# A change to a kernel

A Trainium2 kernel in raw Bass. Each change is traced through the code before it is run; then its result is given, and at the end why.

## The inputs

From the reference program:

~~~python
D_MODEL = 1024
BATCH = 1
SEQ = 256
DEPTH = 2
ATT_HEADS = 8
ATT_HEAD_DIM = 64
ATT_W = ATT_HEADS * ATT_HEAD_DIM
Q_BLOCK = 128
SSM_GROUP = 16
SSM_GROUPS = 16
SSM_W = SSM_GROUP * SSM_GROUPS
SSM_STATE = 64
DT_MIN = 1e-3
DT_MAX = 1e-1
CONV_W = 256
CONV_K = 31
N_BRANCH = 3
D_FF = 2816
N_EXPERTS = 8
TOP_K = 2
D_FF_EXPERT = 3584
N_DENSE = (DEPTH + 1) // 2
N_MOE = DEPTH // 2
EPS = 1e-6
Q_END = ATT_W
K_END = 2 * ATT_W
V_END = 3 * ATT_W
F_END = V_END + ATT_HEADS
U_END = F_END + SSM_W
C_END = U_END + 2 * CONV_W
N_IN = C_END + N_BRANCH * D_MODEL
SPLITS = [Q_END, K_END, V_END, F_END, U_END, C_END]
kernel_name = "gated_parallel_fox_s5_conformer_moe_trunk"
~~~

The reference program's inputs, by name, type and shape:

~~~text
x: float32 [1, 256, 1024]
g_mix: float32 [2, 1024]
w_in: float32 [2, 1024, 5384]
b_in: float32 [2, 5384]
ssm_a_re: float32 [2, 16, 64]
ssm_a_im: float32 [2, 16, 64]
ssm_log_dt: float32 [2, 16]
ssm_b_re: float32 [2, 16, 64, 16]
ssm_b_im: float32 [2, 16, 64, 16]
ssm_c_re: float32 [2, 16, 16, 64]
ssm_c_im: float32 [2, 16, 16, 64]
ssm_d: float32 [2, 16, 16]
ssm_w_glu: float32 [2, 256, 512]
conv_w: float32 [2, 31, 256]
conv_b: float32 [2, 256]
conv_ln_g: float32 [2, 256]
conv_ln_b: float32 [2, 256]
w_att_out: float32 [2, 512, 1024]
w_ssm_out: float32 [2, 256, 1024]
w_conv_out: float32 [2, 256, 1024]
w_o: float32 [2, 1024, 1024]
g_ffn: float32 [2, 1024]
ffn_w_gate: float32 [1, 1024, 2816]
ffn_w_up: float32 [1, 1024, 2816]
ffn_w_down: float32 [1, 2816, 1024]
moe_w_router: float32 [1, 1024, 8]
moe_b_router: float32 [1, 8]
moe_w_gate: float32 [1, 8, 1024, 3584]
moe_w_up: float32 [1, 8, 1024, 3584]
moe_w_down: float32 [1, 8, 3584, 1024]
g_final: float32 [1024]
~~~

## The kernel

This version passes the check below. Parts that the changes do not touch are left out, as marked.

~~~python
from contextlib import ExitStack
import concourse.bass as bass
from concourse import mybir
P = 128
F32 = mybir.dt.float32
U32 = mybir.dt.uint32
F32R = mybir.dt.float32r
ALU = mybir.AluOpType
ACT = mybir.ActivationFunctionType
AX_X = mybir.AxisListType.X
EPS = 1e-6
MASKED = -1e30
TWO_PI = 6.283185307179586
TWO_PI_A = 6.28125
TWO_PI_B = 0.0019340515136718750
TWO_PI_C = TWO_PI - TWO_PI_A - TWO_PI_B
ROUND_MAGIC = 12582912.0
UNIT = 2048
TRUNK_RING = 3
TRUNK_SPLIT = 2
UNIT_RING = 7
SPLIT_RING = 3
def hybrid_trunk(nc, t, out):
    DEPTH, D, N_IN = t["w_in"].shape
    T = t["x"].shape[1]
    KT, TT = D // P, T // P
    G, S, GH = t["ssm_b_re"].shape[1:]
    H = (N_IN - 3 * D - G * GH - 2 * t["conv_w"].shape[2]) // (3 * 64 + 1)
    DH = 64
    AW = H * DH
    V_AT, F_AT = 2 * AW, 3 * AW
    U_AT = F_AT + H
    C_AT = U_AT + G * GH
    CK, CW = t["conv_w"].shape[1:]
    G_AT = C_AT + 2 * CW
    DFF = t["ffn_w_gate"].shape[2]
    NE, _, DFE = t["moe_w_gate"].shape[1:]
    NJ = G * S // P
    HJ = NJ // 2
    PAD = CK - 1
    assert (D, T, AW, G * GH, CW, NJ) == (1024, 256, 512, 256, 256, 8) and DEPTH == 2
    ctx = ExitStack()
    with ctx:
        def sb(name, shape, dt=F32):
            handle = ctx.enter_context(nc.sbuf_tensor(name, shape, dt))
            size = 4
            for n in shape[1:]:
                size *= n
            address[name] = nc.sbuf_base - size
            return handle
        address = {}
        def over(name, shape, dt, where, at=0):
            return nc.alloc_sbuf_tensor_at(name, shape, dt, offset=address[where] + at)
        WEIGHTS = (TRUNK_RING + 2 * TRUNK_SPLIT) * UNIT
        arena = sb("arena", [P, WEIGHTS + KT * T + 48 * T])
        raw = arena[:, 0:TRUNK_RING * UNIT].rearrange("p (r n) -> p r n", n=UNIT)
        raw_hi = over("raw_hi", [P, TRUNK_SPLIT, UNIT], F32R, "arena", 4 * TRUNK_RING * UNIT)
        raw_lo = over("raw_lo", [P, TRUNK_SPLIT, UNIT], F32R, "arena", 4 * (TRUNK_RING + TRUNK_SPLIT) * UNIT)
        hT_hi = sb("hT_hi", [P, KT, T], F32R)
        hT_lo = over("hT_lo", [P, KT, T], F32R, "arena", 4 * WEIGHTS)
        assert UNIT_RING * UNIT == WEIGHTS
        at = WEIGHTS + KT * T
        MIX_ONLY = at
        gates = arena[:, at:at + 24 * T].rearrange("p (n t) -> p n t", t=T)
        at += 24 * T
        phase = arena[:, at:at + 2 * HJ * T].rearrange("p (c j t) -> p c j t", c=2, t=T)
        at += 2 * HJ * T
        state = arena[:, at:at + 2 * HJ * T].rearrange("p (c j t) -> p c j t", c=2, t=T)
        at += 2 * HJ * T
        rot_tmp = arena[:, at:at + 1024].rearrange("p (c j t) -> p c j t", c=2, t=T)
        at += 1024
        back_flat = arena[:, at:at + 1024]
        back_tmp = back_flat.rearrange("p (c j t) -> p c j t", c=2, t=T)
        at += 1024
# ... lines 75 to 119 left out
        before, ones_mat, slot_iota = acc_f[:, 0:P], acc_f[:, P:2 * P], acc_f[:, 2 * P:3 * P]
# ... lines 121 to 127 left out
        NROW = 30 + 12 + 8 + 8 + 8 + CK * CW // P
# ... lines 129 to 145 left out
        SC = DEPTH * NJ
# ... lines 147 to 166 left out
        bank = [ctx.enter_context(nc.psum_tensor(f"bank{i}", [P, 512], F32)) for i in range(8)]
        def halves(b):
            return bank[b][:, :].rearrange("p (a t) -> p a t", a=2)
        BI = 0
        QK = 30
        GM, GF = 42, 50
        SD, CB, LG, LB = 58, 60, 62, 64
        CWC = 66
        def sems(names):
            return {n: ctx.enter_context(nc.semaphore(n)) for n in names.split()}
        raw_full = [ctx.enter_context(nc.semaphore(f"raw_full{i}")) for i in range(TRUNK_RING)]
        unit_full = [ctx.enter_context(nc.semaphore(f"unit_full{i}")) for i in range(UNIT_RING)]
        rows_in = [ctx.enter_context(nc.semaphore(f"rows_in{l}")) for l in range(DEPTH)]
        g = sems("x_in states_in mats_in side_in gain_in final_in out_done "
                 "trunk_hi trunk_lo trunk_used pe_params act_params "
                 "pool_const pool_order dve_const dve_order act_order dve_theta act_trig dve_states "
                 "ffn_act_silu ffn_hidden ffn_act_hi ffn_lo acc_read "
# ... lines 184 to 187 left out
        PER = dict(pe_f=1, act_qk=12, dve_v=2, dve_fz=2, act_f=2, dve_f=9, dve_u=2, act_cg=2, dve_cv=2,
# ... lines 189 to 193 left out
        S_ = sems(" ".join(PER))
        loads, free_at, split_of, place_of = [], [], [], []
        def k_tiles(w):
            return w.rearrange("(k p) n -> p k n", p=P)
        def load(free, *parts):
            r, at, out_ = len(loads) % TRUNK_RING, 0, []
            for src in parts:
                k, n = src.shape[1:]
                out_.append((raw[:, r, at:at + k * n].rearrange("p (k n) -> p k n", n=n), src))
                at += k * n
            assert at <= UNIT
            loads.append(out_)
            if free is None:
                place_of.append(len(loads) - 1)
                free = (g["trunk_lo"], len(place_of))
                split_of.append(len(place_of) - 1)
            else:
                split_of.append(None)
            free_at.append(free)
        U_V, U_U, U_C, U_G, U_MIX = 4, 6, 7, 9, 21
        N_PAIR = DFF // (2 * P)
        dense = []
        for q in range(N_PAIR):
            dense += [("gate", q), ("up", q)] + ([("down", q - 1)] if q else [])
        dense += [("down", N_PAIR - 1)]
        split_at = {}
        plain_at = {}
        for l in range(DEPTH):
            split_at[l] = len(place_of)
            w = t["w_in"][l]
            for c in [*range(0, F_AT, 256), *range(U_AT, N_IN, 256)]:
                load(None, k_tiles(w[:, c:c + 256]))
            plain_at[l] = len(loads)
            load((S_["pe_glu"], l * PER["pe_glu"] + 2), k_tiles(t["ssm_w_glu"][l]))
            for i in range(4):
# ... lines 229 to 232 left out
                load((S_["pe_wo"], l * PER["pe_wo"] + i + 1), k_tiles(t["w_o"][l, 256 * i:256 * i + 256]))
            if l == 0:
                split_at["dense"] = len(place_of)
                for kind, q in dense:
                    w = t["ffn_w_" + kind][0]
                    c = slice(256 * q, 256 * q + 256)
                    load(None, k_tiles(w[c, :] if kind == "down" else w[:, c]))
        assert split_at["dense"] == split_at[0] + U_MIX
        def ahead(m):
            return min(m + TRUNK_SPLIT, split_at["dense"] - 1) if m < split_at["dense"] else m + TRUNK_SPLIT
        full_at, count = [], [0] * TRUNK_RING
        for n, parts in enumerate(loads):
            count[n % TRUNK_RING] += 16 * len(parts)
            full_at.append(count[n % TRUNK_RING])
        last_in = [max(n for n in range(len(loads)) if n % TRUNK_RING == r) for r in range(TRUNK_RING)]
        E_CH = DFE // 512
        units = []
        for c in range(E_CH + 1):
            if c < E_CH:
# ... lines 252 to 254 left out
        NU = len(units)
# ... lines 256 to 259 left out
        def _(sp):
            sp.dma_start(x_sb[:], t["x"][0].rearrange("(a p) d -> p a d", p=P)).then_inc(g["x_in"], 16)
            for n, parts in enumerate(loads):
                if n >= TRUNK_RING:
                    sp.wait_ge(*free_at[n - TRUNK_RING])
                for dst, src in parts:
                    sp.dma_start(dst, src).then_inc(raw_full[n % TRUNK_RING], 16)
            def expert_loads(e, v):
                for n, (kind, c, h) in enumerate(units):
# ... lines 269 to 276 left out
                    if n < UNIT_RING:
                        sp.wait_ge(*(free_at[last_in[r]] if r < TRUNK_RING else (g["trunk_used"], len(place_of))))
                    sp.wait_ge(g["split_lo"], v * NU + (n + 1))
                    sp.dma_start(dst, w.rearrange("o (k p) n -> p (o k) n", p=P)).then_inc(unit_full[r], 16)
# ... lines 281 to 290 left out
        def _(pool):
            done = [0]
            def link(ins):
                done[0] += 1
                ins.then_inc(g["pool_order"], 1)
                pool.wait_ge(g["pool_order"], done[0])
            def const(ins):
                ins.then_inc(g["pool_const"], 1)
# ... lines 299 to 326 left out
            def forget_weights(l):
                for at_ in (0, 32):
                    pool.dma_start(wf[:, :, at_:at_ + H], k_tiles(t["w_in"][l][:, F_AT:U_AT])).then_inc(g["side_in"], 16)
                    pool.dma_start(bf[at_:at_ + H, l:l + 1],
                                   t["b_in"][l, F_AT:U_AT].rearrange("(n o) -> n o", o=1)).then_inc(g["side_in"], 16)
            forget_weights(0)
            pool.dma_start(w_router[:], k_tiles(t["moe_w_router"][0])).then_inc(g["side_in"], 16)
            pool.dma_start(b_router[:], t["moe_b_router"][0].rearrange("(n o) -> n o", o=1)).then_inc(g["side_in"], 16)
            for l in range(DEPTH):
                if l:
                    pool.wait_ge(S_["pe_f"], l)
                    forget_weights(l)
                pool.wait_ge(g["dve_states"], 1)
                pool.wait_ge(g["mats_in"], 128)
                j0 = l * NJ
                f_re, f_im = (sm[:, k, j0:j0 + NJ].rearrange("p (j o) -> p j o", o=1).to_broadcast([P, NJ, GH])
                              for k in (10, 11))
                link(pool.tensor_tensor(b_bar[:, 0], b_raw[:, 0, l], f_re, ALU.mult))
                link(pool.tensor_tensor(b_tmp[:, 0], b_raw[:, 1, l], f_im, ALU.mult))
                link(pool.tensor_tensor(b_bar[:, 1], b_raw[:, 1, l], f_re, ALU.mult))
                link(pool.tensor_tensor(b_tmp[:, 1], b_raw[:, 0, l], f_im, ALU.mult))
                link(pool.tensor_tensor(b_bar[:, 0], b_bar[:, 0], b_tmp[:, 0], ALU.subtract))
                link(pool.tensor_tensor(b_bar[:, 1], b_bar[:, 1], b_tmp[:, 1], ALU.add))
                pool.wait_ge(S_["pe_tr"], 2 * l * PER["pe_tr"] + 4)
                for half in range(2):
# ... lines 352 to 393 left out
                    for q in range(2):
                        pair = 2 * half + q
                        pool.wait_ge(S_["dve_scan"], l * PER["dve_scan"] + pair + 1)
                        y_re, y_im = (state[:, c, 2 * q:2 * q + 2] for c in range(2))
                        c_, s_ = (phase[:, c, 2 * q:2 * q + 2] for c in range(2))
# ... lines 399 to 404 left out
                        pool.tensor_tensor(y_im, y_im, tb, ALU.add).then_inc(S_["pool_back"], 1)
                        pool.wait_ge(S_["pool_back"], l * PER["pool_back"] + pair + 1)
            pool.wait_ge(S_["dve_merge"], DEPTH * 4)
            link(pool.memset(acc_f[:, 0:2 * P], 1.0))
# ... lines 409 to 414 left out
        def _(act):
            for l in range(DEPTH):
                def row_load(at, src):
                    act.dma_start(rows[at:at + src.shape[0], l, :], src).then_inc(rows_in[l], 16)
# ... lines 419 to 435 left out
            def layer_params(l):
                act.wait_ge(g["pe_params"], (1, 3)[l])
                act.activation(cols[:, l], bank[7 - l][:, 0:NROW], ACT.Copy).then_inc(g["act_params"], 1)
            def state_functions():
                act.wait_ge(g["dve_theta"], 1)
                act.activation(sm[:, 0], sm[:, 0], ACT.Exp).then_inc(g["act_trig"], 1)
                act.wait_ge(g["dve_theta"], 2)
                act.activation(sm[:, 3], sm[:, 3], ACT.Exp).then_inc(g["act_trig"], 1)
                act.activation(sm[:, 4], sm[:, 4], ACT.Sin).then_inc(g["act_trig"], 1)
                act.activation(sm[:, 5], sm[:, 5], ACT.Sin).then_inc(g["act_trig"], 1)
            highs = [0]
            def high_until(last):
                while highs[0] <= min(last, len(place_of) - 1):
                    m = highs[0]
                    n = place_of[m]
                    act.wait_ge(raw_full[n % TRUNK_RING], full_at[n])
                    if m >= TRUNK_SPLIT:
                        act.wait_ge(g["trunk_used"], m - TRUNK_SPLIT + 1)
                    act.activation(raw_hi[:, m % TRUNK_SPLIT], raw[:, n % TRUNK_RING], ACT.Copy).then_inc(g["trunk_hi"], 1)
                    highs[0] += 1
            def used(m):
                high_until(ahead(m))
                act.wait_ge(g["trunk_used"], m + 1)
            def norm(m, gain):
                if m == 0:
# ... lines 461 to 483 left out
            def gate_sigmoids(l, first, last):
                for n in range(first, last):
                    used(split_at[l] + U_G + n)
                    for a in range(2):
                        i = 2 * n + a
                        act.activation(gates[:, i], halves(6 + n % 2)[:, a], ACT.Sigmoid,
                                       bias=cols[:, l, BI + 6 + i:BI + 7 + i]).then_inc(S_["act_gate"], 1)
            def mats(l, half):
                for n in range(4):
                    act.wait_ge(S_["pe_mats"], l * PER["pe_mats"] + 4 * half + n + 1)
                    if half and n < 2:
                        act.wait_ge(S_["pe_bu"], l * PER["pe_bu"] + 2)
                    if half and n >= 2:
                        act.wait_ge(S_["pe_y"], l * PER["pe_y"] + 1)
                    dst = (b_mat if n < 2 else c_mat)[:, n % 2].rearrange("p j n -> p (j n)")
                    act.activation(dst, bank[n][:, :], ACT.Copy).then_inc(S_["act_mats"], 1)
            def exps(l, grp):
                act.wait_ge(S_["dve_max"], l * PER["dve_max"] + grp + 1)
                if grp:
                    act.wait_ge(S_["pe_pt"], l * PER["pe_pt"] + 4)
                for h in range(4):
                    s = bank[h]
                    act.activation(probs[:, h, 0:P], s[:, 0:P], ACT.Exp, bias=att_max[:, 0, h:h + 1], scale=0.125,
                                   accum_out=att_sum[:, 0, h:h + 1]).then_inc(S_["act_exp"], 1)
                    act.activation(probs[:, h, P:384], s[:, P:384], ACT.Exp, bias=att_max[:, 1, h:h + 1], scale=0.125,
                                   accum_out=att_sum[:, 1, h:h + 1]).then_inc(S_["act_exp"], 1)
            def probs_out(l, grp):
                for h in range(4):
                    act.wait_ge(S_["pe_pt"], l * PER["pe_pt"] + 4 * grp + h + 1)
                    if grp:
                        act.wait_ge(S_["pe_att"], l * PER["pe_att"] + 2)
                    act.activation(probsT[:, h], bank[h][:, 0:384], ACT.Copy).then_inc(S_["act_pt"], 1)
            for l in range(DEPTH):
# ... lines 517 to 519 left out
                for b in range(4):
# ... lines 521 to 526 left out
                    for a in range(2):
# ... lines 528 to 532 left out
                        else:
                            if b == 2 and a == 0:
                                act.wait_ge(g["pool_const"], 4)
                            for o in range(2):
                                r = slice(64 * o, 64 * o + 64)
                                act.activation(k_pad[r, 2 * j + o], src[r], ACT.Identity,
                                               bias=cols[r, l, QK + 4 + j:QK + 5 + j]).then_inc(S_["act_qk"], 1)
                high_until(split_at[l] + U_U + 1)
                act.wait_ge(S_["dve_fz"], l * PER["dve_fz"] + 2)
                act.activation(fz[:, 1], fz[:, 1], ACT.Exp, scale=-1.0).then_inc(S_["act_f"], 1)
                act.wait_ge(S_["act_f"], l * PER["act_f"] + 1)
                act.activation(fz[:, 1], fz[:, 1], ACT.Ln, bias=1.0).then_inc(S_["act_f"], 1)
                used(split_at[l] + U_C + 1)
                for a in range(2):
                    act.activation(conv_sig[:, a], halves(5)[:, a], ACT.Sigmoid,
                                   bias=cols[:, l, BI + 4 + a:BI + 5 + a]).then_inc(S_["act_cg"], 1)
                mats(l, 0)
                exps(l, 0)
                gate_sigmoids(l, 0, 4)
                probs_out(l, 0)
                gate_sigmoids(l, 4, 6)
                mats(l, 1)
                exps(l, 1)
                gate_sigmoids(l, 6, 10)
                probs_out(l, 1)
                gate_sigmoids(l, 10, 12)
                act.wait_ge(S_["dve_z"], l * PER["dve_z"] + 2)
                act.activation(ssm_g[:], ssm_z[:], ACT.Gelu_apprx_tanh).then_inc(S_["act_gelu"], 1)
                act.wait_ge(S_["dve_ln"], l * PER["dve_ln"] + 3)
                act.activation(ln_r[:], ln_r[:], ACT.Sqrt).then_inc(S_["act_ln"], 1)
                act.wait_ge(S_["pe_glu"], l * PER["pe_glu"] + 2)
                act.activation(ssm_sig[:], halves(5)[:, :], ACT.Sigmoid).then_inc(S_["act_glu"], 1)
# ... lines 565 to 571 left out
                norm(2 * l + 1, GF)
                if l == 0:
                    for n, (kind, q) in enumerate(dense):
                        if kind == "gate":
                            used(split_at["dense"] + n)
                            if q >= 2:
                                act.wait_ge(g["ffn_hidden"], q - 1)
                            act.activation(silu_g[:, q % 2], halves(4 + q % 2)[:, :], ACT.Silu).then_inc(g["ffn_act_silu"], 1)
                        elif kind == "up":
                            high_until(split_at["dense"] + n + TRUNK_SPLIT)
                            act.wait_ge(g["ffn_hidden"], q + 1)
                            if q >= 2:
                                act.wait_ge(g["trunk_used"], split_at["dense"] + dense.index(("down", q - 2)) + 1)
                            act.activation(hidden_hi[:, q % 2], hidden[:, q % 2], ACT.Copy).then_inc(g["ffn_act_hi"], 1)
                    high_until(split_at[1] - 1)
                else:
                    def picked_high(v):
                        for n in range(2):
                            act.wait_ge(g["dve_picked"], v * 2 + (n + 1))
                            act.activation(picked_hi[:, 4 * n:4 * n + 4], picked[:, 4 * n:4 * n + 4],
                                           ACT.Copy).then_inc(g["act_picked"], 1)
                    def high(v, n):
                        r, q = n % UNIT_RING, n % SPLIT_RING
                        act.wait_ge(unit_full[r], v * (16 * NU // UNIT_RING) + 16 * (n // UNIT_RING + 1))
                        act.wait_ge(g["unit_used"], v * NU + (n + 1))
                        act.activation(unit_hi[:, q], unit_raw[:, r], ACT.Copy).then_inc(g["split_hi"], 1)
                    def expert(v, last=False):
                        def used(kind, c):
                            act.wait_ge(g["unit_used"], v * NU + (unit_at[kind, c, 1] + 1 + SPLIT_RING))
                        def turn_high(c):
                            act.wait_ge(g["pe_e_turned"], v * E_CH + (c + 1))
                            if c >= 2:
                                used("down", c - 2)
                            act.activation(turned_hi[:, c % 2], bank[4][:, :].rearrange("p (b n) -> p b n", n=P),
                                           ACT.Copy).then_inc(g["act_turned"], 1)
# ... lines 607 to 644 left out
        def _(dve):
            counts = {}
            def step(ins, sem=g["dve_order"]):
                counts[id(sem)] = counts.get(id(sem), 0) + 1
                ins.then_inc(sem, 1)
                dve.wait_ge(sem, counts[id(sem)])
# ... lines 651 to 653 left out
            step(dve.memset(ones_col[:], 1.0))
            step(dve.memset(f_left[:], 0.0))
            dve.memset(f_right[:], 0.0).then_inc(g["split_lo"], UNIT_RING)
            dve.wait_ge(g["split_lo"], UNIT_RING)
            lows = [0]
            def low_until(last):
                while lows[0] <= min(last, len(place_of) - 1):
                    m = lows[0]
                    dve.wait_ge(g["trunk_hi"], m + 1)
                    dve.tensor_tensor(raw_lo[:, m % TRUNK_SPLIT], raw[:, place_of[m] % TRUNK_RING],
                                      raw_hi[:, m % TRUNK_SPLIT].bitcast(F32), ALU.subtract).then_inc(g["trunk_lo"], 1)
                    lows[0] += 1
            def used(m):
                low_until(ahead(m))
                dve.wait_ge(g["trunk_used"], m + 1)
            def norm(m, gain):
                dve.wait_ge(S_["act_ss"], m * PER["act_ss"] + 2)
                step(dve.tensor_scalar(st[:, m, 1], st[:, m, 0], 1.0 / D, EPS, ALU.mult, ALU.add))
                step(dve.reciprocal(st[:, m, 1], st[:, m, 1]), S_["dve_rv"])
                dve.wait_ge(S_["act_sd"], m * PER["act_sd"] + 1)
                step(dve.tensor_scalar(hn[:, 0], x_sb[:, 0], st[:, m, 2, 0:1], None, ALU.mult), S_["dve_hn"])
                if gain is None:
                    return
                if m == 0:
                    dve.wait_ge(g["states_in"], 48)
# ... lines 679 to 681 left out
                if m < 3:
                    low_until((0, split_at["dense"], split_at[1])[m])
                for k in range(KT):
                    dve.wait_ge(S_["act_ht"], m * PER["act_ht"] + 2 * (k // 2) + 2)
# ... lines 686 to 688 left out
            def discretise():
                dve.wait_ge(g["pe_params"], 2)
                step(dve.tensor_copy(scol[:], bank[5][:, 0:48]))
                a_re, a_im = scol[:, 0:SC], scol[:, SC:2 * SC]
# ... lines 693 to 721 left out
                step(dve.tensor_tensor(sm[:, 11], sm[:, 8], sm[:, 7], ALU.mult))
                low_until(2)
                for n in range(7):
                    if n == 4:
                        low_until(3)
                    zr, zi = rot_pow[:, 0, n], rot_pow[:, 1, n]
                    step(dve.tensor_tensor(sm[:, 12], zr, zr, ALU.mult))
                    step(dve.tensor_tensor(sm[:, 13], zi, zi, ALU.mult))
                    step(dve.tensor_tensor(rot_pow[:, 0, n + 1], sm[:, 12], sm[:, 13], ALU.subtract))
                    step(dve.scalar_tensor_tensor(rot_pow[:, 1, n + 1], zr, 2.0, zi, ALU.mult, ALU.mult),
                         g["dve_states"] if n == 6 else g["dve_order"])
            def rotate_scan(l, pair):
                half, q = pair // 2, pair % 2
                next_gate = split_at[l] + U_G + (2 if pair == 1 else 8)
                if q:
                    low_until(next_gate)
                dve.wait_ge(S_["pool_phase"], l * PER["pool_phase"] + half + 1)
                dve.wait_ge(S_["pe_bu"], l * PER["pe_bu"] + pair + 1)
                if pair == 2:
                    dve.wait_ge(S_["pe_y"], l * PER["pe_y"] + 1)
                re, im = halves(4)[:, :], halves(5)[:, :]
                c_, s_ = (phase[:, c, 2 * q:2 * q + 2] for c in range(2))
                y_re, y_im = (state[:, c, 2 * q:2 * q + 2] for c in range(2))
                step(dve.tensor_tensor(rot_tmp[:, 0], re, c_, ALU.mult))
                step(dve.tensor_tensor(rot_tmp[:, 1], im, s_, ALU.mult))
                step(dve.tensor_tensor(y_re, rot_tmp[:, 0], rot_tmp[:, 1], ALU.add))
                step(dve.tensor_tensor(rot_tmp[:, 0], im, c_, ALU.mult))
                step(dve.tensor_tensor(rot_tmp[:, 1], re, s_, ALU.mult))
                step(dve.tensor_tensor(y_im, rot_tmp[:, 0], rot_tmp[:, 1], ALU.subtract), S_["dve_bu"])
                if q:
                    low_until(next_gate + 1)
                for c in range(2):
                    for a in range(2):
                        j = l * NJ + 2 * pair + a
                        y = state[:, c, 2 * q + a]
                        step(dve.tensor_tensor_scan(y, sm[:, 3, j:j + 1].to_broadcast([P, T]), y, 0.0,
                                                    ALU.mult, ALU.add),
                             S_["dve_scan"] if c and a else g["dve_order"])
            def softmax_max(l, grp):
                dve.wait_ge(S_["pe_s"], l * PER["pe_s"] + 4 * grp + 4)
                if grp:
                    dve.wait_ge(S_["act_exp"], l * PER["act_exp"] + 8)
                for h in range(4):
                    step(dve.reduce_max(att_max[:, 0, h:h + 1], bank[h][:, 0:P], AX_X))
                    step(dve.reduce_max(att_max[:, 1, h:h + 1], bank[h][:, P:384], AX_X))
                step(dve.tensor_scalar(att_max[:], att_max[:], -0.125, None, ALU.mult), S_["dve_max"])
            def forget_right(l, grp):
                for h in range(4):
                    hd = 4 * grp + h
                    step(dve.tensor_scalar(f_right[0:64, h], f_sum[:], f_scale[:, hd:hd + 1], f_shift[:, hd:hd + 1],
                                           ALU.mult, ALU.add), S_["dve_f"])
            def softmax_norm(l, grp):
                dve.wait_ge(S_["act_exp"], l * PER["act_exp"] + 8 * grp + 8)
                step(dve.reciprocal(att_rs[:], att_sum[:]))
                for o, (a, b) in enumerate(((0, P), (P, 384))):
                    step(dve.tensor_tensor(probs[:, :, a:b], probs[:, :, a:b],
                                           att_rs[:, o].rearrange("p (h o) -> p h o", o=1).to_broadcast([P, 4, b - a]),
                                           ALU.mult), S_["dve_p"])
            def attention_out(l, grp):
                for q in range(2):
                    dve.wait_ge(S_["pe_att"], l * PER["pe_att"] + 2 * grp + q + 1)
                    for o in range(2):
                        r = slice(64 * o, 64 * o + 64)
                        j = 2 * grp + q
                        step(dve.tensor_scalar(attT[r, j], halves(q)[r, o], cols[r, l, QK + 8 + j:QK + 9 + j], None,
                                               ALU.add), S_["dve_att"])
            def conv_taps(l, a):
                w = lambda k: cols[:, l, CWC + 2 * k + a:CWC + 2 * k + a + 1]
                step(dve.tensor_scalar(conv_acc[:, a], conv_in[:, a, 0:T], w(0), cols[:, l, CB + a:CB + a + 1],
                                       ALU.mult, ALU.add))
                first_low = split_at[l] + U_G + (2, 8)[a]
                for k in range(1, CK):
                    if k % 7 == 0:
                        low_until(min(first_low + k // 7, split_at[l] + U_MIX - 1))
                    step(dve.scalar_tensor_tensor(conv_acc[:, a], conv_in[:, a, k:k + T], w(k), conv_acc[:, a],
                                                  ALU.mult, ALU.add), S_["dve_conv"] if k == CK - 1 else g["dve_order"])
            def ssm_out(l, half):
                dve.wait_ge(S_["pe_y"], l * PER["pe_y"] + half + 1)
                step(dve.scalar_tensor_tensor(ssm_z[:, half], uT[:, half], cols[:, l, SD + half:SD + half + 1],
                                              halves(4)[:, 0], ALU.mult, ALU.add), S_["dve_z"])
            for l in range(DEPTH):
                norm(2 * l, GM)
                if l == 0:
                    discretise()
                low_until(split_at[l] + 3)
                dve.wait_ge(g["small_hi"], l + 1)
                step(dve.tensor_tensor(small_lo[:], wf[:], small_hi[:].bitcast(F32), ALU.subtract), g["small_lo"])
                used(split_at[l] + U_V + 1)
                for a in range(TT):
                    step(dve.tensor_copy(v_sb[:, a], bank[a][:, :]), S_["dve_v"])
# ... lines 812 to 814 left out
                step(dve.scalar_tensor_tensor(fz[:, 1], fz[:, 0], -1.0, fz[:, 0], ALU.mult, ALU.max), S_["dve_fz"])
                used(split_at[l] + U_U)
                for a in range(2):
                    step(dve.tensor_scalar(uT[:, a], halves(3)[:, a], cols[:, l, BI + a:BI + a + 1], None, ALU.add),
                         S_["dve_u"])
                dve.wait_ge(S_["act_f"], l * PER["act_f"] + 2)
                step(dve.scalar_tensor_tensor(fz[:, 0], fz[:, 0], 0.0, fz[:, 1], ALU.min, ALU.subtract))
                dve.wait_ge(g["pool_const"], 3)
                step(dve.tensor_tensor_scan(f_sum[:], ones_col[:].to_broadcast([64, T]), fz[:, 0], 0.0,
# ... lines 824 to 826 left out
                forget_right(l, 0)
                low_until(split_at[l] + U_G + 1)
                dve.wait_ge(S_["act_cg"], l * PER["act_cg"] + 2)
                dve.wait_ge(g["pool_const"], 4)
                for a in range(2):
                    step(dve.scalar_tensor_tensor(conv_in[:, a, PAD:PAD + T], halves(4)[:, a],
                                                  cols[:, l, BI + 2 + a:BI + 3 + a], conv_sig[:, a],
                                                  ALU.add, ALU.mult), S_["dve_cv"])
                rotate_scan(l, 0)
                softmax_max(l, 0)
                softmax_norm(l, 0)
                forget_right(l, 1)
                rotate_scan(l, 1)
                conv_taps(l, 0)
                attention_out(l, 0)
                ssm_out(l, 0)
                rotate_scan(l, 2)
                low_until(split_at[l] + U_G + 7)
                softmax_max(l, 1)
                softmax_norm(l, 1)
                rotate_scan(l, 3)
                conv_taps(l, 1)
                attention_out(l, 1)
                for a in range(2):
                    if a == 0:
                        dve.wait_ge(S_["pe_ln"], l * PER["pe_ln"] + 1)
                    step(dve.tensor_tensor(conv_acc[:, a], conv_acc[:, a], halves(6)[:, 0], ALU.subtract))
                step(dve.tensor_tensor(conv_sig[:], conv_acc[:], conv_acc[:], ALU.mult), S_["dve_ln"])
                ssm_out(l, 1)
# ... lines 856 to 886 left out
                if l == 0:
                    for n, (kind, q) in enumerate(dense):
                        if kind == "up":
# ... lines 890 to 894 left out
                            dve.tensor_tensor(hidden_lo[:, q % 2], hidden[:, q % 2], hidden_hi[:, q % 2].bitcast(F32),
                                              ALU.subtract).then_inc(g["ffn_lo"], 1)
                    dve.wait_ge(g["trunk_used"], split_at[1])
                    for n in range(4):
                        xs = x_sb[:, n // 2, (n % 2) * 512:(n % 2 + 1) * 512]
                        step(dve.tensor_tensor(xs, xs, bank[n][:, :], ALU.add), g["acc_read"])
                else:
                    def low(v, n):
                        dve.wait_ge(g["split_hi"], v * NU + (n + 1))
                        r, q = n % UNIT_RING, n % SPLIT_RING
                        dve.tensor_tensor(unit_lo[:, q], unit_raw[:, r], unit_hi[:, q].bitcast(F32),
                                          ALU.subtract).then_inc(g["split_lo"], 1)
# ... lines 907 to 942 left out
                    def build_pick(e):
                        for a in range(TT):
                            at_ = place[:, a, e:e + 1] if isinstance(e, int) else place[:, a, bass.ds(e, 1)]
                            wt = w_exp[:, a, e:e + 1] if isinstance(e, int) else w_exp[:, a, bass.ds(e, 1)]
                            dve.tensor_scalar(pick[:, a], slot_iota, at_, None, ALU.is_equal)
                            last = dve.tensor_scalar(spread[:, a], slot_iota, at_, wt, ALU.is_equal, ALU.mult)
                        last.then_inc(g["dve_pick"], 1)
                    def read_picked(v):
                        for n, b in enumerate((7, 4)):
                            dve.wait_ge(g["pe_picked"], v * 2 + (n + 1))
                            gain = cols[:, 1, GF + 4 * n:GF + 4 * n + 4].rearrange("p (k o) -> p k o", o=1)
                            dve.tensor_tensor(picked[:, 4 * n:4 * n + 4],
                                              bank[b][:, :].rearrange("p (k n) -> p k n", n=P),
                                              gain.to_broadcast([P, 4, P]), ALU.mult).then_inc(g["dve_picked"], 1)
                    def picked_low(v):
                        for n in range(2):
                            dve.wait_ge(g["act_picked"], v * 2 + (n + 1))
                            k = slice(4 * n, 4 * n + 4)
                            dve.tensor_tensor(picked_lo[:, k], picked[:, k], picked_hi[:, k].bitcast(F32),
                                              ALU.subtract).then_inc(g["dve_picked_lo"], 1)
                    def expert(e, v, last=False):
                        def turn_low(c):
                            dve.wait_ge(g["act_turned"], v * E_CH + (c + 1))
                            dve.tensor_tensor(turned_lo[:, c % 2], bank[4][:, :].rearrange("p (b n) -> p b n", n=P),
                                              turned_hi[:, c % 2].bitcast(F32),
                                              ALU.subtract).then_inc(g["dve_turned"], 1)
# ... lines 969 to 1022 left out
        def _(pe):
            pe.wait_ge(g["pool_const"], 1)
            def layer_params(l):
                pe.wait_ge(rows_in[l], 9 * 16)
                pe.transpose(bank[7 - l][:, 0:NROW], rows[0:NROW, l], ident[0:NROW, 0:NROW]).then_inc(g["pe_params"], 1)
            layer_params(0)
            def unit_at_once(n, sizes):
                pe.wait_ge(raw_full[n % TRUNK_RING], full_at[n])
                out_, at = [], 0
                for k, w in sizes:
                    out_.append(raw[:, n % TRUNK_RING, at:at + k * w].rearrange("p (k n) -> p k n", n=w))
                    at += k * w
                return out_
            def split_unit(m, k):
                pe.wait_ge(g["trunk_lo"], m + 1)
                return [u[:, m % TRUNK_SPLIT].rearrange("p (k n) -> p k n", k=k) for u in (raw_hi, raw_lo)]
            def product(o, lhs, rhs, n, first=True, last=True):
                for k in range(n):
                    ins = pe.matmul(o, lhs(k), rhs(k), start=(first and k == 0), stop=(last and k == n - 1))
                return ins
            def split_product(o, lhs_hi, lhs_lo, rhs_hi, rhs_lo, first, last):
                pe.matmul(o, lhs_hi, rhs_hi, start=first, stop=False)
                pe.matmul(o, lhs_hi, rhs_lo, start=False, stop=False)
                return pe.matmul(o, lhs_lo, rhs_hi, start=False, stop=last)
            def feature_tiles(b, m, h_of=None):
                w_hi, w_lo = split_unit(m, KT)
                for a in range(2):
                    c = slice(a * P, (a + 1) * P)
                    for k in range(KT):
                        if a == 0 and h_of is not None:
                            pe.wait_ge(S_["dve_ht"], h_of * PER["dve_ht"] + k + 1)
                        ins = split_product(halves(b)[:, a], w_hi[:, k, c], w_lo[:, k, c], hT_hi[:, k], hT_lo[:, k],
                                            k == 0, k == KT - 1)
                ins.then_inc(g["trunk_used"], 1)
            def norm(m):
                pe.wait_ge(S_["dve_hn"], m * PER["dve_hn"] + 1)
                pe.wait_ge(S_["act_hn"], m * PER["act_hn"] + 1)
                for b in range(4):
                    for a in range(2):
                        for tt in range(TT):
                            k = 2 * b + a
                            ins = pe.transpose(halves(b)[:, a, tt * P:(tt + 1) * P], hn[:, tt, k * P:(k + 1) * P], ident[:])
                    ins.then_inc(S_["pe_tr"], 1)
            def gate_jobs(l, first, last):
                for n in range(first, last):
                    if n < 2:
                        pe.wait_ge(S_["act_qk"], l * PER["act_qk"] + 12)
                    else:
                        pe.wait_ge(S_["act_gate"], l * PER["act_gate"] + 2 * n - 2)
                    feature_tiles(6 + n % 2, split_at[l] + U_G + n)
            def mats(l, half):
                if half == 0:
                    pe.wait_ge(S_["dve_v"], l * PER["dve_v"] + 2)
                    pe.wait_ge(S_["dve_u"], l * PER["dve_u"] + 2)
                else:
                    pe.wait_ge(S_["dve_att"], l * PER["dve_att"] + 4)
                    pe.wait_ge(S_["act_pt"], l * PER["act_pt"] + 4)
                for n in range(4):
                    pe.wait_ge(S_["pool_mats"], l * PER["pool_mats"] + 4 * half + n + 1)
                    for j in range(HJ):
                        ins = pe.transpose(bank[n][:, j * P:(j + 1) * P], mat_src[:, n, j * P:(j + 1) * P], ident[:])
                    ins.then_inc(S_["pe_mats"], 1)
            def states_in(l, pair):
                half, q = pair // 2, pair % 2
                pe.wait_ge(S_["act_mats"], l * PER["act_mats"] + 4 * half + 2)
# ... lines 1088 to 1090 left out
                else:
                    pe.wait_ge(S_["dve_bu"], l * PER["dve_bu"] + pair)
                if pair == 2:
                    pe.wait_ge(S_["dve_z"], l * PER["dve_z"] + 1)
# ... lines 1095 to 1098 left out
            def states_out(l, half):
                pe.wait_ge(S_["pool_back"], l * PER["pool_back"] + 2 * half + 2)
                pe.wait_ge(S_["dve_bu"], l * PER["dve_bu"] + 2 * half + 2)
                pe.wait_ge(S_["act_mats"], l * PER["act_mats"] + 4 * half + 4)
                for c in range(2):
                    ins = product(halves(4)[:, 0], lambda j: c_mat[:, c, j], lambda j: state[:, c, j], HJ,
                                  first=(c == 0), last=(c == 1))
                ins.then_inc(S_["pe_y"], 1)
            def scores(l, grp):
                pe.wait_ge(S_["act_qk"], l * PER["act_qk"] + 12)
                pe.wait_ge(S_["dve_f"], l * PER["dve_f"] + 5 + 4 * grp)
                pe.wait_ge(S_["act_mats"], l * PER["act_mats"] + 4 * grp + 4)
                for h in range(4):
                    hd = 4 * grp + h
                    for q, at_, n in ((0, 0, P), (1, P, T)):
                        o = bank[h][:, at_:at_ + n]
                        pe.matmul(o, qT[:, hd // 2, q * P:(q + 1) * P], k_pad[:, hd, 0:n], start=True, stop=False)
                        pe.matmul(o, f_left[:, q * P:(q + 1) * P], f_right[:, h, 0:n], start=False, stop=False)
                        ins = pe.matmul(bank[h][:, at_ + n - P:at_ + n], ident[:], causal[:], start=False, stop=True)
                    ins.then_inc(S_["pe_s"], 1)
            def probs_transposed(l, grp):
                pe.wait_ge(S_["dve_p"], l * PER["dve_p"] + 2 * grp + 2)
                for h in range(4):
                    for n in range(3):
                        ins = pe.transpose(bank[h][:, n * P:(n + 1) * P], probs[:, h, n * P:(n + 1) * P], ident[:])
                    ins.then_inc(S_["pe_pt"], 1)
            def attention(l, grp):
                pe.wait_ge(S_["act_pt"], l * PER["act_pt"] + 4 * grp + 4)
                for q in range(2):
                    j = 2 * grp + q
                    for o in range(2):
                        h = 2 * q + o
                        pe.matmul(halves(q)[:, o], v_sb[:, 0, j * P:(j + 1) * P], probsT[:, h, 0:T], start=True, stop=False)
                        ins = pe.matmul(halves(q)[:, o, P:T], v_sb[:, 1, j * P:(j + 1) * P], probsT[:, h, T:384],
                                        start=False, stop=True)
                    ins.then_inc(S_["pe_att"], 1)
            for l in range(DEPTH):
                m0, n0 = split_at[l], plain_at[l]
                norm(2 * l)
                if l == 0:
                    pe.wait_ge(g["states_in"], 48)
                    pe.transpose(bank[5][:, 0:32], srow[:], ident[0:32, 0:32])
                    pe.wait_ge(g["dve_const"], 4)
                    pe.transpose(bank[5][:, 32:48], ldt_row[:], ident[0:16, 0:16]).then_inc(g["pe_params"], 1)
                for b in range(4):
                    if l == 0 and b == 1:
# ... lines 1145 to 1149 left out
                for h in range(2):
                    w_hi, w_lo = split_unit(m0 + U_V + h, KT)
                    for a in range(TT):
                        c = slice(a * P, (a + 1) * P)
                        for k in range(KT):
                            ins = split_product(halves(a)[:, h], hT_hi[:, k, c], hT_lo[:, k, c], w_hi[:, k], w_lo[:, k],
                                                k == 0, k == KT - 1)
                    ins.then_inc(g["trunk_used"], 1)
                pe.wait_ge(g["small_lo"], l + 1)
                for k in range(KT):
# ... lines 1160 to 1225 left out
                if l == 0:
                    for n, (kind, q) in enumerate(dense):
# ... lines 1228 to 1235 left out
                        for k in range(2):
                            for b in range(4):
                                c, h = slice(b // 2 * P, b // 2 * P + P), slice(b % 2 * 512, b % 2 * 512 + 512)
                                ins = split_product(bank[b][:, :], hidden_hi[:, q % 2, k, c], hidden_lo[:, q % 2, k, c],
                                                    w_hi[:, k, h], w_lo[:, k, h], q + k == 0,
                                                    q == N_PAIR - 1 and k == 1)
                        ins.then_inc(g["trunk_used"], 1)
                else:
                    pe.wait_ge(g["small_lo"], DEPTH + 1)
# ... lines 1245 to 1263 left out
                    def gather(v):
                        pe.wait_ge(g["dve_pick"], v + 1)
                        for n, b in enumerate((7, 4)):
                            for k in range(4):
                                f0 = (4 * n + k) * P
                                ins = product(bank[b][:, k * P:(k + 1) * P], lambda a: hn[:, a, f0:f0 + P],
                                              lambda a: pick[:, a], TT)
                            ins.then_inc(g["pe_picked"], 1)
                    def expert(e, v, last=False):
                        def unit(n, k):
                            pe.wait_ge(g["split_lo"], v * NU + (n + 1 + UNIT_RING))
                            q = n % SPLIT_RING
                            return [u[:, q].rearrange("p (k n) -> p k n", k=k) for u in (unit_hi, unit_lo)]
                        def turn(c):
                            pe.wait_ge(g["ffn_hidden"], v * E_CH + (N_PAIR + c + 1))
                            if c:
                                pe.wait_ge(g["dve_turned"], v * E_CH + c)
                            for k in range(4):
                                ins = pe.transpose(bank[4][:, k * P:(k + 1) * P],
                                                   e_hidden[:, c % 2, k * P:(k + 1) * P], ident[:])
                            ins.then_inc(g["pe_e_turned"], 1)
# ... lines 1285 to 1335 left out
_INS = ["x", "g_mix", "w_in", "b_in", "ssm_a_re", "ssm_a_im", "ssm_log_dt", "ssm_b_re", "ssm_b_im", "ssm_c_re",
# ... lines 1337 to 1339 left out
def kernel(**inputs):
# ... lines 1341 to 1345 left out
    for name in _INS:
        a = np.ascontiguousarray(inputs[name])
        arrays[f"in_{name}"] = a
        t[name] = nc.dram_tensor(f"in_{name}", a.shape, mybir.dt.from_np(a.dtype), kind="ExternalInput").ap()
    shape = inputs["x"].shape
    out = nc.dram_tensor("out", shape, F32, kind="ExternalOutput").ap()
# ... lines 1352 to 1354 left out
~~~

## The check

Each version is built for the chip and then run in the instruction-level simulator with its race detector on. The run must end, and the outputs must be finite and agree with the reference within bounds. A version can fail by a data race, a semaphore race, a deadlock, NaN or inf, wrong values, a read of memory that it has not written, or a refusal by the build. The simulator fills memory that was never written with NaN and refuses most reads of bytes that still belong to an earlier tile.

## Change 1, to the kernel above

~~~diff
--- before.py
+++ after.py
@@ -16,8 +16,8 @@
 TWO_PI_C = TWO_PI - TWO_PI_A - TWO_PI_B
 ROUND_MAGIC = 12582912.0
 UNIT = 2048
-TRUNK_RING = 3
-TRUNK_SPLIT = 2
+TRUNK_RING = 4
+TRUNK_SPLIT = 3
 UNIT_RING = 7
 SPLIT_RING = 3
 def hybrid_trunk(nc, t, out):
@@ -51,11 +51,11 @@
         address = {}
         def over(name, shape, dt, where, at=0):
             return nc.alloc_sbuf_tensor_at(name, shape, dt, offset=address[where] + at)
-        WEIGHTS = (TRUNK_RING + 2 * TRUNK_SPLIT) * UNIT
+        WEIGHTS = (TRUNK_RING + TRUNK_SPLIT) * UNIT
         arena = sb("arena", [P, WEIGHTS + KT * T + 48 * T])
         raw = arena[:, 0:TRUNK_RING * UNIT].rearrange("p (r n) -> p r n", n=UNIT)
         raw_hi = over("raw_hi", [P, TRUNK_SPLIT, UNIT], F32R, "arena", 4 * TRUNK_RING * UNIT)
-        raw_lo = over("raw_lo", [P, TRUNK_SPLIT, UNIT], F32R, "arena", 4 * (TRUNK_RING + TRUNK_SPLIT) * UNIT)
+        raw_lo = over("raw_lo", [P, TRUNK_RING, UNIT], F32R, "arena")
         hT_hi = sb("hT_hi", [P, KT, T], F32R)
         hT_lo = over("hT_lo", [P, KT, T], F32R, "arena", 4 * WEIGHTS)
         assert UNIT_RING * UNIT == WEIGHTS
@@ -205,7 +205,7 @@
             loads.append(out_)
             if free is None:
                 place_of.append(len(loads) - 1)
-                free = (g["trunk_lo"], len(place_of))
+                free = (g["trunk_used"], len(place_of))
                 split_of.append(len(place_of) - 1)
             else:
                 split_of.append(None)
@@ -239,7 +239,7 @@
                     load(None, k_tiles(w[c, :] if kind == "down" else w[:, c]))
         assert split_at["dense"] == split_at[0] + U_MIX
         def ahead(m):
-            return min(m + TRUNK_SPLIT, split_at["dense"] - 1) if m < split_at["dense"] else m + TRUNK_SPLIT
+            return min(m + TRUNK_SPLIT - 1, split_at["dense"] - 1) if m < split_at["dense"] else m + TRUNK_SPLIT - 1
         full_at, count = [], [0] * TRUNK_RING
         for n, parts in enumerate(loads):
             count[n % TRUNK_RING] += 16 * len(parts)
@@ -338,6 +338,7 @@
                     forget_weights(l)
                 pool.wait_ge(g["dve_states"], 1)
                 pool.wait_ge(g["mats_in"], 128)
+                pool.wait_ge(g["pe_params"], 3)
                 j0 = l * NJ
                 f_re, f_im = (sm[:, k, j0:j0 + NJ].rearrange("p (j o) -> p j o", o=1).to_broadcast([P, NJ, GH])
                               for k in (10, 11))
@@ -547,11 +548,13 @@
                     act.activation(conv_sig[:, a], halves(5)[:, a], ACT.Sigmoid,
                                    bias=cols[:, l, BI + 4 + a:BI + 5 + a]).then_inc(S_["act_cg"], 1)
                 mats(l, 0)
+                high_until(split_at[l] + U_G + 2)
                 exps(l, 0)
                 gate_sigmoids(l, 0, 4)
                 probs_out(l, 0)
                 gate_sigmoids(l, 4, 6)
                 mats(l, 1)
+                high_until(split_at[l] + U_G + 8)
                 exps(l, 1)
                 gate_sigmoids(l, 6, 10)
                 probs_out(l, 1)
@@ -578,7 +581,7 @@
                                 act.wait_ge(g["ffn_hidden"], q - 1)
                             act.activation(silu_g[:, q % 2], halves(4 + q % 2)[:, :], ACT.Silu).then_inc(g["ffn_act_silu"], 1)
                         elif kind == "up":
-                            high_until(split_at["dense"] + n + TRUNK_SPLIT)
+                            high_until(split_at["dense"] + n + TRUNK_SPLIT - 1)
                             act.wait_ge(g["ffn_hidden"], q + 1)
                             if q >= 2:
                                 act.wait_ge(g["trunk_used"], split_at["dense"] + dense.index(("down", q - 2)) + 1)
@@ -660,7 +663,8 @@
                 while lows[0] <= min(last, len(place_of) - 1):
                     m = lows[0]
                     dve.wait_ge(g["trunk_hi"], m + 1)
-                    dve.tensor_tensor(raw_lo[:, m % TRUNK_SPLIT], raw[:, place_of[m] % TRUNK_RING],
+                    r = place_of[m] % TRUNK_RING
+                    dve.tensor_tensor(raw_lo[:, r], raw[:, r],
                                       raw_hi[:, m % TRUNK_SPLIT].bitcast(F32), ALU.subtract).then_inc(g["trunk_lo"], 1)
                     lows[0] += 1
             def used(m):
@@ -732,7 +736,7 @@
                          g["dve_states"] if n == 6 else g["dve_order"])
             def rotate_scan(l, pair):
                 half, q = pair // 2, pair % 2
-                next_gate = split_at[l] + U_G + (2 if pair == 1 else 8)
+                next_gate = split_at[l] + U_G + (3 if pair == 1 else 9)
                 if q:
                     low_until(next_gate)
                 dve.wait_ge(S_["pool_phase"], l * PER["pool_phase"] + half + 1)
@@ -789,7 +793,7 @@
                 w = lambda k: cols[:, l, CWC + 2 * k + a:CWC + 2 * k + a + 1]
                 step(dve.tensor_scalar(conv_acc[:, a], conv_in[:, a, 0:T], w(0), cols[:, l, CB + a:CB + a + 1],
                                        ALU.mult, ALU.add))
-                first_low = split_at[l] + U_G + (2, 8)[a]
+                first_low = split_at[l] + U_G + (3, 9)[a]
                 for k in range(1, CK):
                     if k % 7 == 0:
                         low_until(min(first_low + k // 7, split_at[l] + U_MIX - 1))
@@ -834,6 +838,7 @@
                                                   ALU.add, ALU.mult), S_["dve_cv"])
                 rotate_scan(l, 0)
                 softmax_max(l, 0)
+                low_until(split_at[l] + U_G + 2)
                 softmax_norm(l, 0)
                 forget_right(l, 1)
                 rotate_scan(l, 1)
@@ -843,6 +848,7 @@
                 rotate_scan(l, 2)
                 low_until(split_at[l] + U_G + 7)
                 softmax_max(l, 1)
+                low_until(split_at[l] + U_G + 8)
                 softmax_norm(l, 1)
                 rotate_scan(l, 3)
                 conv_taps(l, 1)
@@ -1035,7 +1041,8 @@
                 return out_
             def split_unit(m, k):
                 pe.wait_ge(g["trunk_lo"], m + 1)
-                return [u[:, m % TRUNK_SPLIT].rearrange("p (k n) -> p k n", k=k) for u in (raw_hi, raw_lo)]
+                return [u.rearrange("p (k n) -> p k n", k=k)
+                        for u in (raw_hi[:, m % TRUNK_SPLIT], raw_lo[:, place_of[m] % TRUNK_RING])]
             def product(o, lhs, rhs, n, first=True, last=True):
                 for k in range(n):
                     ins = pe.matmul(o, lhs(k), rhs(k), start=(first and k == 0), stop=(last and k == n - 1))
~~~

### Trace

1. The diff, hunk by hunk:
   - `TRUNK_RING` goes from 3 to 4 and `TRUNK_SPLIT` from 2 to 3.
   - `WEIGHTS` becomes (4+3)·2048. `raw_lo` becomes four slots at arena offset 0, the bytes of `raw`.
   - A split load is freed by `trunk_used`, not `trunk_lo`.
   - `ahead` becomes `m + TRUNK_SPLIT - 1`.
   - Pool gains a wait for `pe_params` 3.
   - ACT gains `high_until` U_G+2 and U_G+8 before the two `exps`.
   - ACT's dense "up" uses `TRUNK_SPLIT - 1`.
   - `low_until` writes `raw_lo[:, r]` from `raw[:, r]`.
   - `next_gate` and `first_low` become 3 and 9.
   - DVE gains `low_until` U_G+2 and U_G+8 after the two `softmax_max`.
   - `split_unit` takes hi at m%3 and lo at `place_of[m]`%4.

2. Space. Before, 3+4 = 7 units; now 4+3 = 7, so `UNIT_RING * UNIT == WEIGHTS` holds. `raw` covers units 0–3, `raw_hi` units 4–6, and `hT_lo` starts at the same offset. Nothing grows.

3. Does the in-place subtraction lose anything? DVE reads `raw[:, r]` and writes the same addresses elementwise. Both tensors are 4-byte with identical patterns. The Trainium skill's VectorE page warns about partial overlap in the two-port mode, but gives `tensor_tensor` no such mode, and this overlap is exact. The other reader of raw, ACT's high, finishes before `trunk_hi` m+1, which DVE waits for. PE reads lo only after `wait_ge(g["trunk_lo"], m + 1)`. PE names `raw_lo`, whose bytes the F32R output has just written. Closed.

4. Slot reuse by SP. Load 4 (slot 0) waits for `free_at[0]` = `trunk_used` 1, after PE has read hi and lo of unit 0. That follows trunk_lo 1 and trunk_hi 1, so DVE and ACT are also done. Middle trip: load 30, the first dense one, slot 2, waits for load 26's `pe_wo` value. This takes one glu load, four loads from the part of that loop that is left out, and four w_o loads. In each slot `raw_full` counts loads that are issued only after the previous one was consumed, so two increments of different loads are not in flight together.

5. `raw_hi` slots. High m writes m%3 after `trunk_used >= m - 3 + 1`, so unit m-3 is finished. For m=3 that is trunk_used 1. The DVE reader of the old slot precedes PE through trunk_lo. No overwrite is early.

6. Does the lookahead deadlock? `used(m)` runs `high_until(m+2)`, as before. High m+2 needs trunk_used m, that is unit m-1, and its DMA needs the load four places earlier. Before, it needed unit m itself. The new demand is weaker. In dense, "up" n asks for n+2, also as before, needing only trunk_used n. The last "up" is n=30 and asks for 32, the last dense unit. DVE's lines 890–894 are left out.

7. Layer start. `discretise` calls `low_until(3)`, which needs trunk_hi 4. High 3 formerly needed trunk_used 2, now only 1. So `dve_states` no longer implies that PE finished unit 1. Could Pool's `b_bar` or `b_tmp` writes hit bytes that PE reads in `layer_params(1)`? Their placement is left out. The added `pool.wait_ge(g["pe_params"], 3)` restores that edge: values 1 and 2 are `layer_params(0)` and the `ldt_row` transpose, and ACT's `(1, 3)[l]` identifies 3 as layer 1's. PE does not wait for Pool's later work to reach it on the printed lines, and the old chain already made Pool wait for PE this far. For l=1 it is already met.

8. First half of attention, relative to m0 (U_G = 9). ACT's `high_until(m0+11)` after `mats(l, 0)` needs trunk_used m0+9, already met by `used(U_C + 1)`, and load m0+7 used. It passes without a gate. DVE's `low_until(U_G + 2)` follows `softmax_max(l, 0)`, so `dve_max` is already raised and `exps` can go on.

9. `rotate_scan(l, 1)` begins with `low_until(U_G+3)`. ACT makes high U_G+3 inside `used(U_G+1)`, after gate 0 is used; trunk_used m0+10 is the need. Before, low U_G+2 needed high U_G+2, which also needed gate 0 used. Before its scans U_G+4 needs gate 1, as U_G+3 did. Does the shift close a cycle? PE has gates 0 and 1 lo from `low_until(U_G + 1)`, so no.

10. `conv_taps(l, 0)` now asks for U_G+4, 5, 6, 7 at k=7, 14, 21, 28. U_G+7 is made in `used(U_G+5)` after gate 4 and after `probs_out(l, 0)`. Formerly U_G+6 at k=28 was made in `used(U_G+4)`, also after `probs_out` and needing gate 4 used. At k=21 the new U_G+6 must pass `probs_out(l, 0)` earlier than before; that needs pe_pt, hence `dve_p`, given already by `softmax_norm(l, 0)`. k=28 made the same demand before. No new cycle.

11. Second half. `high_until(U_G + 8)` after `mats(l, 1)` needs trunk_used U_G+6, met by the earlier `used(U_G+5)`. DVE asks for it after `dve_max` of group 1. `rotate_scan(l, 3)` asks for U_G+9 (gate 6) and U_G+10 (gate 7), the same gates as before. `conv_taps(l, 1)` asks for 10, 11, then is capped at `U_MIX - 1` = U_G+11; high U_G+11 needs gate 8. ACT's `gate_sigmoids(l, 6, 10)` reaches it in `used(U_G+9)`.

12. Plain loads. Load 21 waits for unit 17 used, load 23 for unit 19 (gate 10), and load 24 for unit 20 (gate 11). Could PE want w_o before gates 10 and 11? PE's order is left out. ACT issues `gate_sigmoids(l, 10, 12)` before the gelu on which glu rests, which agrees with gates first. This stays a small doubt.

13. Expert handover. `r < TRUNK_RING` now covers 0–3, each last held by a w_o load and waiting for its `pe_wo`; 4–6 are `raw_hi` and wait for all of `trunk_used`. The earlier lo writes in slots 0–3 precede those last loads. Ordered.

14. PSUM order. Gate banks 6 and 7 rest on `act_qk` for the first two gates and then on `act_gate`, scores on `act_mats` and `pe_s`, scans on `pe_bu`; none of these uses the moved lows as its guard. Dense highs keep their places in ACT's program.

15. Weighing. No printed line yields a fault. The riskiest access is lo written over raw, closed by `trunk_hi` before it and by `(g["trunk_used"], len(place_of))` before the slot's reload. The remaining risk is hidden overlays that leaned on the old, stronger trunk_used edge, and the order of w_o against the last gates. The forecast is a pass.

Verdict before the run: it passes the check (chance of passing: 82 in 100).

### Result

The version passed the check.

## Why change 1 passed

A near version failed with a data race:

~~~text
RaceCondition: Single-core race (core 0)
WRITE(arena) without proper synchronization with prior op READ(arena) which is PE instruction #68, but this WRITE is only synchronized with PE instructions through #67.
Prior Instruction I-5560 :  PE Matmult wait:S[rows_in1]>=144 out=[dt.float32@bank6_set:[[512, 128], [1, 128]]] in=[dt.float32@ident_set:[[128, 128], [1, 128]], dt.float32@arena_set+28288:[[28672, 128], [1, 128]]] start_tensor_calc=True stop_tensor_calc=True is_transpose=True tile_size=(128, 128) tile_position=(0, 0)  update:S[pe_params]++1
[cut]
~~~

From that version to this one:

~~~diff
--- before.py
+++ after.py
@@ -339,4 +339,5 @@
                 pool.wait_ge(g["dve_states"], 1)
                 pool.wait_ge(g["mats_in"], 128)
+                pool.wait_ge(g["pe_params"], 3)
                 j0 = l * NJ
                 f_re, f_im = (sm[:, k, j0:j0 + NJ].rearrange("p (j o) -> p j o", o=1).to_broadcast([P, NJ, GH])
~~~

The easiest break is at the start of layer 0. `discretise` runs `low_until(3)` before it raises `dve_states`, and that needs high 3. `act.wait_ge(g["trunk_used"], m - TRUNK_SPLIT + 1)` formerly asked for 2 there; with a split of 3 it asks for 1. Pool's start therefore no longer implies that PE has finished unit 1.

The near version lacks only `pool.wait_ge(g["pe_params"], 3)`. Its message names PE #68, waiting on `rows_in1` at 144 and raising `pe_params`: the transpose in `layer_params(1)`. By count, 1 (`layer_params(0)`) + 16 (`norm`) + 2 (state transposes) + 48 (unit 0) = 67, which is what `trunk_used` 1 covers. That places the transpose straight after unit 0; the call itself is left out.

The read starts at arena element 28288, inside `back_flat` (27648 to 28671). The writer is cut off; likely it is one of Pool's writes to `back_tmp`, which lies over `back_flat`. The third `pe_params` increment is that transpose, so the added line orders it before Pool's later writes.

The deciding rule comes from the message: one engine's write needs a synchronised path past another engine's earlier read of the same bytes. In the old kernel, `trunk_used` 2 gave that path.

On a chip. No chip run of this version is shown, and a pass in the simulator leaves that open.

The trace in hindsight. The forecast was right. Step 7 decided it: high 3 "formerly needed trunk_used 2, now only 1", and the added `pe_params` wait restores the edge. The near run confirms the first half, since the write was ordered only through #67; the pass with the one added line bears out the second. Recounting the lookaheads, gate indices and positions within `dense` gives the same numbers.

Step 7 rested on a left-out overlay. The message shows that the bytes read lie in `arena`, though not the writer. Steps 4 and 12 rested on left-out loads and PE order, and step 6 left DVE's dense lines open. The pass settles the doubt over w_o against the last gates, and over other hidden overlays, for the simulator only.

To carry over. When a deeper split ring weakens a wait such as `trunk_used`, check which unrelated engines used that wait transitively to order a reused buffer, and whether a direct wait on the reader replaces it.
